# A change to a kernel

A Trainium2 kernel in raw Bass. Each change is traced through the code before it is run; then its result is given, and at the end why.

## The inputs

From the reference program:

~~~python
D_MODEL = 1024
BATCH = 1
SEQ = 256
DEPTH = 1
ATT_HEADS = 8
ATT_KV_HEADS = 2
ATT_HEAD_DIM = 64
ATT_GROUP = ATT_HEADS // ATT_KV_HEADS
WINDOW = 128
BLOCK = 128
ML_HEADS = 4
ML_HEAD_DIM = 128
ML_CHUNK = 64
CONV_WIDTH = 4
MEM_LEN = 256
X_HEADS = 4
X_HEAD_DIM = 128
N_GROUPS = 4
EXPERTS_PER_GROUP = 8
N_EXPERTS = N_GROUPS * EXPERTS_PER_GROUP
TOP_K = 2
D_EXPERT = 512
MOE_BLOCK = 128
EPS = 1e-6
ATT_Q = ATT_HEADS * ATT_HEAD_DIM
ATT_KV = ATT_KV_HEADS * ATT_HEAD_DIM
ML_W = ML_HEADS * ML_HEAD_DIM
MIX_WIDTH = ATT_Q + ML_W
IN_SPLITS = [ATT_Q, ATT_KV, ATT_KV, 2 * ML_W, ML_W, ML_W, 2 * ML_HEADS]
IN_COLS = sum(IN_SPLITS)
IN_OFFSETS = [int(v) for v in np.cumsum(IN_SPLITS)[:-1]]
DEPTH_2 = 2
N_MIXERS = 4
D_FF = 2816
REL_BUCKETS = 32
REL_MAX_DIST = 2048
REL_HEADS = 8
A_HEADS = 8
A_HEAD_DIM = D_MODEL // A_HEADS
IDX_HEADS = 8
IDX_DIM = 64
TOPK_MAX = 256
Q_BLOCK = 128
A_IN = 3 * D_MODEL + IDX_HEADS * IDX_DIM + IDX_DIM + IDX_HEADS
B_CHUNK = 128
B_GROUPS = 8
def setup_inputs(seed=0):
    out = dict(first_inputs(seed))
    for name, value in second_inputs(seed + 1).items():
        if name != "x":
            out[name + "_2"] = value
    return out
def setup_inputs(seed=0):
    import zlib
    import numpy as np
    out = dict(_drawn_inputs(seed))
    spreads = {}
    factors = {'norm_cross': 8.0,
     'norm_mem': 4.162,
     'b_router_group': 16.131,
     'b_router_expert': 4.452,
     'b_b_in_2': 4.06,
     'b_ln_g_2': 3.416,
     'b_ln_b_2': 8.0,
     'norm_ffn': 3.106,
     'b_b_sp_2': 3.334}
    for name, (base, spread) in spreads.items():
        noise = np.random.default_rng([zlib.crc32(name.encode()), seed]).standard_normal(out[name].shape)
        drawn = base * np.exp(spread * noise) if base else spread * noise
        out[name] = __import__('jax').numpy.asarray(drawn.astype(out[name].dtype))
    for name, factor in factors.items():
        out[name] = (out[name] * factor).astype(out[name].dtype)
    return out
~~~

## The kernel

This version passes the check below. Parts that the changes do not touch are left out, as marked.

~~~python
import itertools
import numpy as np
import concourse.bass as bass
from concourse import mybir
from contextlib import ExitStack
F32 = mybir.dt.float32
F32R = mybir.dt.float32r
I32 = mybir.dt.int32
ALU = mybir.AluOpType
ACT = mybir.ActivationFunctionType
AX = mybir.AxisListType
NEG = -1.0e30
# ... lines 13 to 18 left out
CONST_AT = {"ident": (0, 128), "upper": (128, 512), "eye": (640, 512), "causal": (1152, 512),
            "iota": (1664, 32), "ones": (1696, 128), "alibi": (1828, 2048), "places": (3876, 256),
            "before": (4132, 32), "slot": (4164, 8), "ranks": (4172, 128), "odd": (4300, 64)}
CONST_W = 4364
KEPT_W = 1828
# ... lines 24 to 30 stand in the diff
def shape_constants():
    p = np.arange(128)[:, None]
    s = np.arange(256)[None, :]
# ... lines 34 to 37 left out
    put("ident", np.eye(128))
    put("upper", np.stack([(p + 128 * j) <= s for j in range(2)], 1).astype(np.float32))
# ... lines 40 to 61 left out
    def up(self, name):
        assert name not in self.now, name
        self.n += self.step
        self.now[name] = self.n
        return self.sem, self.step
    def at(self, name):
        assert not self.known or name in self.known, name
        return self.sem, self.known.get(name, self.step)
# ... lines 70 to 73 left out
def weight_parts():
    parts, stage = [], {}
# ... lines 76 to 84 left out
    def ffn(name, i, j):
# ... lines 86 to 115 left out
    rows, columns = ((0, 0), (512, 0)), ((0, 0), (0, 512))
# ... lines 117 to 151 left out
def split_plan(order, more_at):
    buffer, left, after, extra = {}, {}, {}, {}
# ... lines 154 to 160 left out
        after[j] = None
# ... lines 162 to 165 left out
PLACES = {"ua": ((5672, 4096),), "ub": ((38472, 4096),), "uc": ((42568, 4096),), "ud": ((46664, 4096),),
          "ue": ((9768, 4096),), "uf": ((13864, 2048), (50760, 2048)), "ug": ((20008, 4096),), "uh": ((24104, 4096),),
          "ui": ((28200, 4096),), "uj": ((15912, 4096),)}
OPEN = tuple(PLACES)
# ... lines 170 to 172 left out
STEADY = tuple(n for n in OPEN if n not in SPLITS)
RINGS = {"w0": "ua", "w1": "ua", "w2": "ue", "w3": "ue", "w4": "uf"}
def expert_places(first, n):
    at, oldest = {}, list(OPEN)
    for x in range(n):
        some = OPEN if x < n - 20 else STEADY if x < n - len(LAST) else LAST
        at[first + x] = next(p for p in oldest if p in some)
        oldest.remove(at[first + x])
# ... lines 181 to 187 stand in the diff
class Kernel:
    def __init__(self, nc, ctx, a, out, counts):
        self.nc, self.a, self.out = nc, a, out
# ... lines 191 to 195 left out
        self.first, self.memory, self.cross, self.moe, self.f0, self.A, self.f1, self.f2, self.B, self.f3, self.end = [
            Stage(make, n) for n in STAGES]
        self.rest = Stage(make, "rest")
        self.w_hi, self.w_lo, self.w_used = make("w_hi"), make("w_lo"), make("w_used")
        self.d = {n: make("d_" + n, 16) for n in LANDINGS}
        self.parts, self.at = weight_parts()
        first, f0 = self.at["moe"], self.at["f0"]
# ... lines 203 to 205 left out
        self.lands = place
        self.before_it, last = {}, {}
# ... lines 208 to 212 left out
        self.expert = range(first, f0)
# ... lines 214 to 216 left out
        self.buffer, self.left, self.after, self.extra = split_plan(split, self.at["a_out"])
        for x in range(SPLIT):
            self.left[f0 + x] = max(i for i in self.expert if place[i] in SPLITS)
        at = self.place
        self.cst = at("cst", 0, KEPT_W)
        self.gcol = at("gcol", 1832, 128)
        self.rows = at("rows", 1960, 128)
# ... lines 224 to 230 left out
        self.PS = ctx.enter_context(nc.psum_tensor("PS", [128, 4096], F32))
        self.xn_d = nc.dram_tensor("xn_d", (256, 1024), F32, kind="Internal").ap()
        self.y_d = nc.dram_tensor("y_d", (512, 1024), F32, kind="Internal").ap()
        self.toep = nc.dram_tensor("toep", (8, 128, 512), F32, kind="Internal").ap()
        self.ident, self.iota, self.ones = [self.const(n) for n in ("ident", "iota", "ones")]
        late = self.cst[:, CONST_AT["eye"][0]:CONST_AT["eye"][0] + LATE_W]
        self.late, self.places, self.before, self.slot = late, late[:, 0:256], late[:, 256:288], late[:, 288:296]
        self.ranks, self.odd = late[:, 296:424], late[:, 424:488]
        self.upper = self.const("upper").rearrange("p (j s) -> p j s", j=2)
# ... lines 240 to 245 left out
        self.mx, self.dn, self.esk, self.lf, self.gi, self.ga = [tiny(16) for _ in range(6)]
# ... lines 247 to 258 left out
        self.mem, self.memg = here("mem", 4096, 2, 1024), here("memg", 6144, 2, 1024)
        self.xs1 = here("xs1", 8192, 2, 1024)
        self.gmem = here("gmem", 18464, 1024)
# ... lines 262 to 271 left out
        self.crow, self.sel = here("crow", 13344, 256)[0:4, :], here("sel", 13600, 512)[0:4, :]
# ... lines 273 to 279 left out
        self.warm = here("warm", 20512, 128)
# ... lines 281 to 287 left out
        self.hT_ = here("hTs", 1536, 4, 128)
# ... lines 289 to 291 left out
        self.gfin = here("gfin", 13344, 1024)
        self.Z, self.none = here("Z", 5120, 4, 32), at("none", 4912, 64)
        self.rt, self.both = here("rt", 6080, 2, 36), here("both", 5248, 2, 32, dtype=F32R)
        self.lists2 = at("ints2", 4976, 64, dtype=I32)
        self.six2, self.gix2 = self.lists2[:, 0:32], self.lists2[:, 32:64]
        self.wr, self.wrg_flat = here("wr", 20512, 8, 36), at("wrg", 4648, 384)
        self.wrg = self.wrg_flat[:, 0:288].rearrange("p (k n) -> p k n", n=36)
        self.xgT = (here("xgT0", 4096, 8, 128), here("xgT1", 5120, 8, 128))
        self.Rk, self.H = at("Rk", 4136, 4, 128, dtype=F32R), at("H", 4648, 2, 128)
        self.rest_Rk, self.H0 = here("rest_Rk", 5120, 4, 128, dtype=F32R), here("H0", 5632, 2, 128)
        self.odp, self.odg = here("odp", 5888, 4, 16, dtype=F32R), here("odg", 5952, 4, 32)
        self.o12p = here("o12p", 20512, 4, 16)
        self.wk = here("wk", 20512, 4, 2, 32)
        self.ints, self.tok = here("ints", 20776, 72, dtype=I32), here("tok", 20848, 16)
        self.gseat = here("gseat", 20864, 32)
        self.rseat, self.most = self.gseat[:, 16:32], self.ints[:, 64:65]
        self.upper_r = at("upper_r", 4136, 2, 256, dtype=F32R)
        self.xcol = (at("xcol0", 16936, 4, 256), at("xcol1", 18984, 4, 256))
        self.yr = here("yr", 2048, 2, 1024)
        self.rest_x, self.gs = at("rest_x", 17960, 1024), at("gs", 18984, 512)
        self.od = at("od", 19496, 2, 4, 32, dtype=F32R)
        self.yy = [here(f"yy{x}", 1024 * x, 1024) for x in range(4)]
# ... lines 314 to 316 left out
        self.hT = (here("hTh", 2048, 22, 256, dtype=F32R), here("hTl", 7680, 22, 256, dtype=F32R))
        self.xg_ = here("xg_", 18864, 2, 1024)
        self.gain = self.xtmp.rearrange("p a b -> p (a b)")
# ... lines 320 to 322 left out
        self.qi, self.ki, self.ki2 = here("qi", 6144, 4, 256), here("ki", 7168, 256), here("ki2", 7424, 256)
# ... lines 324 to 352 left out
    def bank(self, b, n=512, o=0):
        return self.PS[:, b * 512 + o:b * 512 + o + n]
    def gate_bank(self, m, h, c, t):
        return 4 + 2 * t + c % 2 if m is self.f0 else 4 - h + 2 * (c % 2) + t
    def col(self, name, k=0, n=1):
        o = GAIN[name] + k
        return self.gcol[:, o:o + n]
# ... lines 360 to 365 left out
    def expert_rows(self, i, n, x):
        o = 1024 * (n % 2) + 512 * x
        return self.unit_half(i, n // 2)[:, o:o + 512]
# ... lines 369 to 372 left out
    def pieces(self, i):
# ... lines 374 to 390 left out
def fill_places(sp, k, some):
    for place, h in some:
        i = k.at["moe"] + OPEN.index(place)
        for ready in opened(k, place, h):
            sp.wait_ge(*ready)
        load_half(sp, k, i, h, k.landing(i).up((i, int((place, 1 - h) in FILL[0:FILL.index((place, h))]))))
def load_part(sp, k, i):
# ... lines 398 to 400 left out
    if i in k.expert:
# ... lines 402 to 408 left out
        else:
            sp.dma_start(k.units[k.lands[i]][0], k.part_in(i)).then_inc(*k.landing(i).up((i, 1)))
        return
    if j is not None:
        sp.wait_ge(*(k.w_used if j in k.expert else k.w_lo).at(j))
# ... lines 414 to 419 left out
def split_hi(s, k, i):
    if i is None:
        return
    if k.left[i] is not None:
        s.wait_ge(*k.w_used.at(k.left[i]))
    s.wait_ge(*k.landing(i).at(i))
    s.activation(k.pieces(i)[0], k.raw(i), ACT.Copy).then_inc(*k.w_hi.up(i))
# ... lines 427 to 462 left out
def add_rows(v, k, m, name, t, nn, b, scale=None):
# ... lines 464 to 470 left out
def enter_half(pe, k, m, t, nn, h, xg=None):
# ... lines 472 to 475 left out
        mm = pe.transpose(k.bank(entry_bank(h, t, nn), 128, 128 * j), src[:, t, o:o + 128], k.ident)
    mm.then_inc(*m.pe.up(f"xt{t}.{nn}"))
def enter_tensor(pe, k, m, t, h, xg=None):
    for nn in T:
        enter_half(pe, k, m, t, nn, h, xg)
def enter_gain(v, k, m, t, nn, ready, landed=None, gain=None, xg=None, x=None):
# ... lines 482 to 487 left out
def enter_high(s, k, m, t, h, xt=None, halves=T):
    for nn in halves:
        s.wait_ge(*m.pe.at(f"xt{t}.{nn}"))
        s.activation((k.XT if xt is None else xt)[0][:, 4 * nn:4 * nn + 4, 128 * t:128 * t + 128],
                     k.bank(entry_bank(h, t, nn)).rearrange("p (k i) -> p k i", k=4), ACT.Copy).then_inc(
            *m.s.up(f"xh{t}.{nn}"))
def enter_scalar(s, k, m, t, h, ready, xg=None):
# ... lines 495 to 502 left out
        mm = pe.transpose(k.bank(nn, 128, 128 * j), k.X[:, t, o:o + 128], k.ident)
# ... lines 504 to 520 left out
def enter_squares(s, k, m, t, ready, xg=None):
# ... lines 522 to 524 left out
def enter_low(v, k, m, t, h, xt=None, halves=T):
    for nn in halves:
        hi, lo = [x[:, 4 * nn:4 * nn + 4, 128 * t:128 * t + 128] for x in (k.XT if xt is None else xt)]
        v.wait_ge(*m.s.at(f"xh{t}.{nn}"))
        v.tensor_tensor(lo, k.bank(entry_bank(h, t, nn)).rearrange("p (k i) -> p k i", k=4), hi.bitcast(F32),
                        ALU.subtract).then_inc(*m.v.up(f"xl{t}.{nn}"))
# ... lines 531 to 543 left out
def load_gain(g, k, m, row, used):
    g.wait_ge(*used)
    g.dma_start(k.gain, row.rearrange("(a n) -> a n", a=1).broadcast_to([128, 1024])).then_inc(
        *k.d["gain"].up(m.name))
def first_rows(pe, k, m, i, h):
    def rows(t, k0, k1):
# ... lines 550 to 584 left out
        for nn in T:
# ... lines 586 to 649 left out
def warm(pe, k, left, right, b, n):
    for _ in range(n):
        pe.matmul(k.bank(b, 128), lhsT=left, rhs=right, start=True, stop=True)
def first_tensor(pe, k):
    m, PS, bank, XT, MT, M = k.first, k.PS, k.bank, k.XT, k.MT, k.memory
    pe.wait_ge(*m.v.at("warm"))
    warm(pe, k, k.warm, k.warm, 4, 4)
    pe.wait_ge(*k.d["ident"].at("ident"))
    pe.wait_ge(*k.d["gmix"].at("gmix"))
    pe.transpose(bank(5, 8), k.rows[64:72, :], k.ident[64:72, 64:72]).then_inc(*m.pe.up("gcol"))
    pe.wait_ge(*m.v.at("gcol"))
    for x in range(8):
        mm = pe.transpose(PS[:, 3072 + 128 * x:3200 + 128 * x], k.col("mix", x).broadcast_to([128, 128]), k.ident)
    mm.then_inc(*m.pe.up("gmix"))
# ... lines 664 to 682 left out
    for p in T:
        pe.wait_ge(*m.v.at(f"xl1.{p}"))
        opening(1, 4 * p, 4 * p + 4).then_inc(*k.w_used.up(i + p))
# ... lines 686 to 692 stand in the diff
    pe.wait_ge(*m.v.at("diag1"))
    for t in T:
        mm = pe.matmul(bank(3, 128, 128 * t), lhsT=k.ones, rhs=k.diag[:, t, :], start=True, stop=True)
    mm.then_inc(*m.pe.up("rb"))
    pe.wait_ge(*m.v.at("gc"))
# ... lines 698 to 710 left out
        mm = pe.transpose(bank(3, 8, 256 + 8 * t), k.gT[0:8, 128 * t:128 * t + 128], k.ident[0:8, 0:8])
# ... lines 712 to 746 left out
        mm = pe.matmul(bank(7, 128, 128 * t), lhsT=k.ones, rhs=k.diagm[:, t, :], start=True, stop=True)
# ... lines 748 to 764 left out
    pe.wait_ge(*k.d["cst"].at("cst"))
    for j in T:
        pe.matmul(PS[0:4, 3584:3840], lhsT=gi3[:, j, 0:4], rhs=k.eye[:, j, :], start=j == 0, stop=False)
        mm = pe.matmul(PS[0:4, 3584:3840], lhsT=nlf[:, j, :], rhs=k.upper[:, j, :], start=False, stop=j == 1)
    mm.then_inc(*m.pe.up("crow"))
    rows = [(2, 0, 0, 512), (3, 1, 0, 512)]
# ... lines 771 to 774 left out
    pe.wait_ge(*k.d["sel"].at("sel"))
    for h in range(4):
        mm = pe.matmul(PS[:, 2048 + 256 * h:2304 + 256 * h], lhsT=k.sel[:, 128 * h:128 * h + 128], rhs=k.crow,
                       start=True, stop=True)
# ... lines 779 to 791 left out
        mm = pe.matmul(PS[:, 256 * h:256 * h + 256], lhsT=k.cv[:, h, 128:256], rhs=k.cv[:, 4 + h, :], start=True,
                       stop=True)
# ... lines 794 to 921 left out
    for nn in T:
# ... lines 923 to 927 left out
    for nn in columns:
# ... lines 929 to 935 left out
def first_vector(v, k):
    m, PS, bank, XT, M, c = k.first, k.PS, k.bank, k.XT, k.memory, k.cross
    i = k.at["in"]
    v.memset(k.warm, 0.0).then_inc(*m.v.up("warm"))
    v.memset(k.mhalf, -0.5)
    def scaled(t):
        for nn in T:
            enter_gain(v, k, m, t, nn, k.d[f"x{t}"].at(t), m.pe.at("gmix"), PS[:, 3072:4096], k.xs1)
    v.wait_ge(*m.pe.at("gcol"))
    v.tensor_copy(k.col("mix", 0, 8), bank(5, 8)).then_inc(*m.v.up("gcol"))
# ... lines 946 to 954 left out
    enter_low(v, k, m, 1, 0)
# ... lines 956 to 958 left out
    for t in T:
        v.wait_ge(*m.g.at(f"rs{t}"))
        v.tensor_scalar(k.diag[:, t, :], k.ident, k.rstd[:, t:t + 1], None, ALU.mult).then_inc(*m.v.up(f"diag{t}"))
# ... lines 962 to 968 stand in the diff
    for t in T:
        for nn in T:
            enter_gain(v, k, M, t, nn, k.d["mem"].at("mem"), k.d["gmem"].at("gmem"), k.gmem, k.memg, k.mem)
    enter_low(v, k, M, 0, MEM_BANKS, k.MT)
# ... lines 973 to 989 left out
    v.tensor_tensor(gi3, bank(3, 16, 256).rearrange("p (t g) -> p t g", t=2),
                    k.bgate.unsqueeze(1).broadcast_to([128, 2, 8]), ALU.add).then_inc(*m.v.up("gi"))
    v.wait_ge(*m.v.at("gi"))
    v.scalar_tensor_tensor(ga3, fpre, -1.0, fpre, ALU.mult, ALU.max).then_inc(*m.v.up("ga"))
    v.tensor_scalar(lf3, fpre, 0.0, None, ALU.min).then_inc(*m.v.up("lf0"))
    for t in T:
        v.wait_ge(*M.g.at(f"rs{t}"))
        v.tensor_scalar(k.diagm[:, t, :], k.ident, k.rstdm[:, t:t + 1], None, ALU.mult).then_inc(*m.v.up(f"diagm{t}"))
# ... lines 998 to 1032 left out
        v.tensor_scalar(k.cv[:, b, :], k.qkT[:, b, 1:257], k.col("convw", b), k.col("convb", b), ALU.mult,
                        ALU.add).then_inc(*m.v.up(f"cv{b}.0"))
        for j in range(1, 4):
            v.wait_ge(*m.v.at(f"cv{b}.{j - 1}"))
            v.scalar_tensor_tensor(k.cv[:, b, :], k.qkT[:, b, 1 + j:257 + j], k.col("convw", 8 * j + b), k.cv[:, b, :],
                                   ALU.mult, ALU.add).then_inc(*m.v.up(f"cv{b}.{j}"))
    def conv_in(name, last, b):
        v.wait_ge(*columns_done(k, m, last, name, b % 4))
# ... lines 1041 to 1155 left out
    enter_low(v, k, c, 1, CROSS_BANKS, halves=(0,))
    split_lo(v, k, k.after[i + 3])
    enter_low(v, k, c, 1, CROSS_BANKS, halves=(1,))
# ... lines 1159 to 1202 left out
    v.tensor_tensor(k.wrg, k.wr, wide(k.col("ffn", 0, 8), 8, 36), ALU.mult).then_inc(*k.moe.v.up("wrg"))
    split_lo(v, k, k.after[i])
    low(1)
    for nn in T:
# ... lines 1207 to 1212 left out
def first_scalar(s, k):
    m, PS, bank, a, XT, M, c = k.first, k.PS, k.bank, k.a, k.XT, k.memory, k.cross
# ... lines 1215 to 1246 left out
    s.wait_ge(*m.v.at("ga"))
# ... lines 1248 to 1261 left out
    def turned(t, b, n0):
        s.wait_ge(*m.pe.at(f"pt{t}.{n0}"))
        s.activation(k.pT[:, n0:n0 + 8, :].rearrange("p a b -> p (a b)"), PS[:, 512 * b:512 * b + 1024],
                     ACT.Copy).then_inc(*m.s.up(f"pT{t}.{n0}"))
# ... lines 1266 to 1275 left out
    s.activation(k.crow, PS[0:4, 3584:3840], ACT.Copy).then_inc(*m.s.up("crow"))
# ... lines 1277 to 1296 left out
    for n in range(3):
        s.wait_ge(*m.pe.at(f"st{n}"))
        s.activation(k.pT[:, 4 * n:4 * n + 4, :].rearrange("p a b -> p (a b)"), bank(TURNED[n]), ACT.Copy).then_inc(
            *m.s.up(f"sT{n}"))
    s.wait_ge(*M.g.at("rs1"))
    for t in T:
        s.activation(k.vc[:, t, :], bank(2 + t), ACT.Copy, scale=k.rstdm[:, t:t + 1]).then_inc(*m.s.up(f"vc{t}"))
    split_hi(s, k, k.after[i + 13])
    split_hi(s, k, k.after[i + 14])
    for t in T:
        s.wait_ge(*m.pe.at(f"at{t}"))
        s.activation(XT[0][:, 0:4, 128 * t:128 * t + 128], bank(2 + t).rearrange("p (k i) -> p k i", k=4),
                     ACT.Copy).then_inc(*m.s.up(f"ah{t}"))
# ... lines 1310 to 1318 left out
    for t in T:
        s.wait_ge(*m.pe.at(f"ht{t}"))
        s.activation(XT[0][:, 4:8, 128 * t:128 * t + 128], bank(2 + t).rearrange("p (k i) -> p k i", k=4),
                     ACT.Copy).then_inc(*m.s.up(f"hh{t}"))
# ... lines 1323 to 1329 left out
    def row(t):
        s.wait_ge(*(k.w_used.at(i + 1) if t else c.pe.at("q0")))
        s.activation(k.qrow[:, t, :], bank(t), ACT.Copy).then_inc(*c.s.up(f"q{t}"))
    row(0)
    split_hi(s, k, k.after[i])
    s.wait_ge(*k.d["toep"].at("toep"))
    s.activation(k.upper_r, k.upper, ACT.Copy).then_inc(*k.moe.s.up("upper"))
# ... lines 1337 to 1345 left out
    def high(t):
        s.wait_ge(*c.pe.at(f"o{t}"))
        s.activation(XT[0][:, 0:4, 128 * t:128 * t + 128], bank(t).rearrange("p (h s) -> p h s", h=4),
                     ACT.Copy).then_inc(*c.s.up(f"oh{t}"))
    high(0)
    s.wait_ge(*c.pe.at("pt1"))
    s.activation(k.pcT[:, 1].rearrange("p a b -> p (a b)"), PS[:, 3072:4096], ACT.Copy).then_inc(*c.s.up("pT1"))
    high(1)
    moe_squares(s, k, 0)
    for nn in T:
        plain_copy(s, k, 0, nn)
    half_squares(s, k, 0)
def first_gpsimd(g, k):
    m, a, M, c = k.first, k.a, k.memory, k.cross
# ... lines 1360 to 1366 stand in the diff
                           ("bre", k.brout[:, 4:36], a["b_router_expert"].broadcast_to([128, 32]))):
        g.dma_start(dst, src).then_inc(*k.d["b"].up(name))
    enter_gpsimd(g, k, m)
    g.wait_ge(*m.pe.at("gc"))
    g.dma_start(k.alibi_flat, a["cst"][:, KEPT_W:KEPT_W + 2048]).then_inc(*k.d["b"].up("alibi"))
    g.dma_start(k.attg, a["norm_att_out"].broadcast_to([128, 512])).then_inc(*k.d["ga"].up("ga"))
    g.wait_ge(*m.s.at("frow"))
    g.dma_start(k.toep, k.frow.unsqueeze(1).broadcast_to([8, 128, 512])).then_inc(*k.d["toep"].up("toep"))
    g.dma_start(k.mlg, a["norm_ml_out"].broadcast_to([128, 512])).then_inc(*k.d["gl"].up("gl"))
    enter_gpsimd(g, k, M, k.rstdm)
    g.wait_ge(*m.pe.at("sc1"))
    g.dma_start(k.sel, a["hot"][32:36]).then_inc(*k.d["sel"].up("sel"))
    g.wait_ge(*m.pe.at("pt1.8"))
    g.dma_start(k.gcross, a["norm_cross"].broadcast_to([128, 1024])).then_inc(*k.d["gc"].up("gc"))
    g.wait_ge(*m.pe.at("crow"))
    g.dma_start(k.late, a["cst"][:, LATE_AT:LATE_AT + LATE_W]).then_inc(*k.d["late"].up("late"))
# ... lines 1383 to 1385 left out
    g.dma_start(k.wr[:, :, 0:4], a["w_router_group"][0].rearrange("(k p) n -> p k n", p=128)).then_inc(
        *k.d["wr"].up("wrg"))
    g.dma_start(k.wr[:, :, 4:36], a["w_router_expert"][0].rearrange("(k p) n -> p k n", p=128)).then_inc(
# ... lines 1389 to 1394 left out
def first_sync(sp, k):
    a = k.a
    sp.dma_start(k.cst[:, 0:128], a["cst"][:, 0:128]).then_inc(*k.d["ident"].up("ident"))
    sp.dma_start(k.X[:, 0, :], a["x"][0, 0:128, :]).then_inc(*k.d["x0"].up(0))
# ... lines 1399 to 1402 left out
    sp.dma_start(k.X[:, 1, :], a["x"][0, 128:256, :]).then_inc(*k.d["x1"].up(1))
    load_part(sp, k, 2)
    ones = CONST_AT["iota"][0]
    sp.dma_start(k.cst[:, ones:KEPT_W], a["cst"][:, ones:KEPT_W]).then_inc(*k.d["ones"].up("ones"))
    load_part(sp, k, 3)
    sp.dma_start(k.gmem, a["norm_mem"].broadcast_to([128, 1024])).then_inc(*k.d["gmem"].up("gmem"))
    sp.dma_start(k.mem, a["mem"][0].rearrange("(t p) n -> p t n", p=128)).then_inc(*k.d["mem"].up("mem"))
    load_part(sp, k, 4)
    sp.dma_start(k.cst[:, 128:ones], a["cst"][:, 128:ones]).then_inc(*k.d["cst"].up("cst"))
    for i in range(5, k.at["moe"]):
        load_part(sp, k, i)
def moe_tensor(pe, k):
    m, bank = k.moe, k.bank
# ... lines 1416 to 1426 left out
        mm = pe.matmul(bank(t, 32), lhsT=k.upper_r[:, j, 128 * t:128 * t + 128], rhs=k.both[:, j, :],
                       start=False, stop=t == 0)
# ... lines 1429 to 1439 left out
    pe.wait_ge(*k.d["late"].at("late"))
    pe.wait_ge(*m.s.at("upper"))
# ... lines 1442 to 1479 left out
        mm = pe.matmul(k.bank(2, 16), lhsT=k.Rk[:, q, :], rhs=k.odp[:, q, :], start=q == 0, stop=q == 3)
# ... lines 1481 to 1484 left out
        mm = pe.matmul(k.bank(3, 32), lhsT=k.Rk[:, q, :].bitcast(F32), rhs=k.odg[:, q, :], start=q == 0, stop=q == 3)
    mm.then_inc(*m.pe.up("gates"))
def slots_tensor(pe, k, m, od, p):
    pe.wait_ge(*m.v.at(p + "Rk"))
    out = k.bank(1, 2 * od.shape[3]).rearrange("p (n x) -> p n x", n=2)
# ... lines 1490 to 1502 stand in the diff
        half_product(pe, k, i, 0, b, left, first, final)
        pe.wait_ge(*k.landing(i).at((i, 1)))
    else:
        pe.wait_ge(*k.landing(i).at((i, 1)))
        half_product(pe, k, i, 0, b, left, first, final)
    half_product(pe, k, i, 1, b, left, first, final).then_inc(*k.w_used.up(i))
def experts_tensor(pe, k):
    m, bank = k.moe, k.bank
    def turn_h(j):
        pe.wait_ge(*m.v.at(f"pr{j}"))
        for x in range(4):
            mm = pe.transpose(bank(1, 128, 128 * x), k.hr_[:, 128 * x:128 * x + 128], k.ident)
        mm.then_inc(*m.pe.up(f"ht{j}"))
    def wide_part(kind, j, p, b):
# ... lines 1517 to 1531 stand in the diff
            pe.wait_ge(*m.s.at(f"xc{j}.0g"))
# ... lines 1533 to 1538 stand in the diff
        wide_part("gate", j, 1, 0)
        if j == 0:
# ... lines 1541 to 1548 stand in the diff
        if j:
            pe.wait_ge(*m.v.at(f"PT{j - 1}"))
            for nn in T:
                combine(j - 1, nn)
        if j < 15:
            if j == 0:
                pe.wait_ge(*m.v.at("gseat"))
            tokens_in(pe, k, j + 1)
        wide_part("up", j, 1, 1)
    f, i = k.f0, k.at["f0"]
    def rows(t, k0, k1):
        for kk in range(k0, k1):
            mm = rows_of(pe, bank(k.gate_bank(f, 0, 0, t)), k.XT, kk, t, k.weights(i + kk // 4), kk % 4, 0, 512, kk == 0,
# ... lines 1562 to 1571 stand in the diff
    d = k.at["down", 15][1]
    pe.wait_ge(*k.d["end2"].at(d))
# ... lines 1574 to 1588 stand in the diff
    pe.wait_ge(*f.v.at("xl1.0"))
    pe.wait_ge(*m.s.at("x1.0"))
    rows(1, 0, 2)
    enter_half(pe, k, f, 1, 1, 0)
    rows(1, 2, 4).then_inc(*k.w_used.up(i))
    pe.wait_ge(*k.w_lo.at(i + 1))
    pe.wait_ge(*f.v.at("xl0.1"))
    rows(0, 4, 8)
    pe.wait_ge(*f.v.at("xl1.1"))
    rows(1, 4, 8).then_inc(*k.w_used.up(i + 1))
def moe_vector(v, k):
    m, bank = k.moe, k.bank
# ... lines 1601 to 1632 left out
    def parted(t):
        v.tensor_copy(one[:, t, 0:1], best[:, t, 0:1]).then_inc(*m.v.up(f"one{t}"))
        v.wait_ge(*m.v.at(f"one{t}"))
        v.match_replace(hit[:, t], one[:, t], el[:, t], FOUND).then_inc(*m.v.up(f"first{t}"))
        v.wait_ge(*m.v.at(f"first{t}"))
# ... lines 1638 to 1647 left out
    v.wait_ge(*k.d["late"].at("late"))
# ... lines 1649 to 1663 left out
    v.tensor_copy(k.most, k.df[:, 4:5]).then_inc(*m.v.up("most"))
    v.tensor_tensor(k.gx, k.rt[:, :, 0:4], groups[:, :, 0:1].broadcast_to([128, 2, 4]), ALU.subtract).then_inc(
# ... lines 1666 to 1668 left out
    v.tensor_tensor(k.xgT[0][:, 0:4, :], bank(2).rearrange("p (k i) -> p k i", k=4), wide(k.col("ffn", 0, 4), 4, 128),
                    ALU.mult).then_inc(*m.v.up("xc0.0g"))
# ... lines 1671 to 1687 left out
def slots_ranks(v, k, m, ready, ranks, out, p=""):
    v.wait_ge(*ready)
    v.tensor_tensor(out, ranks.unsqueeze(1).broadcast_to([128, 4, 128]), wide(k.rk, 4, 128), ALU.is_equal).then_inc(
# ... lines 1691 to 1707 left out
def seats_second(v, k, j):
    v.wait_ge(*k.moe.pe.at(f"xt{j}.1g"))
    v.tensor_tensor(k.xgT[j % 2][:, 4:8, :], k.bank(3).rearrange("p (k i) -> p k i", k=4),
                    wide(k.col("ffn", 4, 4), 4, 128), ALU.mult).then_inc(*k.moe.v.up(f"xc{j}.1g"))
# ... lines 1712 to 1722 left out
def experts_vector(v, k):
    m, bank = k.moe, k.bank
# ... lines 1725 to 1728 left out
    def low(j, nn):
        o = slice(512 * nn, 512 * nn + 512)
        v.wait_ge(*m.s.at(f"yh{j}.{nn}"))
        v.scalar_tensor_tensor(k.y[1][:, o], bank(2 + nn), k.gseat[:, j:j + 1], k.y[0][:, o].bitcast(F32), ALU.mult,
                               ALU.subtract).then_inc(*m.v.up(f"yl{j}.{nn}"))
# ... lines 1734 to 1736 left out
    v.tensor_copy(k.gseat, k.bank(3, 32)).then_inc(*m.v.up("gseat"))
    v.wait_ge(*m.v.at("lists"))
    v.wait_ge(*m.v.at("gseat"))
    for j in PAIRS:
# ... lines 1741 to 1746 stand in the diff
        if j < 14:
            tokens_out(v, k, j + 2)
        v.wait_ge(*m.s.at(f"si{j}"))
        v.wait_ge(*k.w_used.at(k.at["up", j][1]))
# ... lines 1751 to 1779 stand in the diff
        enter_low(v, k, f, t, 0, halves=(1,))
    split_lo(v, k, c)
    split_lo(v, k, k.after[a])
def gates_vector(v, k):
# ... lines 1784 to 1790 left out
    v.tensor_scalar(g1, e1, 1.0, None, ALU.add).then_inc(*m.v.up("ga"))
    v.wait_ge(*m.v.at("ga"))
    v.reciprocal(g1, g1).then_inc(*m.v.up("gb"))
    v.wait_ge(*m.v.at("gb"))
    v.tensor_tensor(g1, g1, g2, ALU.mult).then_inc(*m.v.up("gc"))
    v.wait_ge(*m.v.at("gc"))
    v.tensor_tensor(e1, e1, g1, ALU.mult).then_inc(*m.v.up("gd"))
def moe_scalar(s, k):
    m, PS = k.moe, k.PS
# ... lines 1800 to 1813 left out
def experts_scalar(s, k):
    m, bank = k.moe, k.bank
    s.wait_ge(*m.v.at("gseat"))
    def high(j, nn):
        s.wait_ge(*k.w_used.at(k.at["down", j][nn]))
        if j:
            s.wait_ge(*m.pe.at(f"c{j - 1}"))
        s.activation(k.y[0][:, 512 * nn:512 * nn + 512], bank(2 + nn), ACT.Copy,
                     scale=k.gseat[:, j:j + 1]).then_inc(*m.s.up(f"yh{j}.{nn}"))
    def turned(j):
        s.wait_ge(*m.pe.at(f"ht{j}"))
        if j:
            s.wait_ge(*k.w_used.at(k.at["down", j - 1][1]))
        s.activation(k.hT_.rearrange("p k i -> p (k i)"), bank(1), ACT.Copy).then_inc(*m.s.up(f"hc{j}"))
# ... lines 1828 to 1833 stand in the diff
        s.activation(k.sg, bank(0), ACT.Silu, scale=k.rseat[:, j:j + 1]).then_inc(*m.s.up(f"si{j}"))
        if j:
            high(j - 1, 0)
            high(j - 1, 1)
        if j < 15:
            seats_first(s, k, j + 1)
    f, (a, b, c) = k.f0, range(k.at["f0"], k.at["f0"] + SPLIT)
    def residual(t, nn):
        s.wait_ge(*f.v.at(f"xg{t}.{nn}"))
        s.activation(k.X[:, t, 512 * nn:512 * nn + 512], bank(4 + 2 * t + nn), ACT.Copy).then_inc(*m.s.up(f"x{t}.{nn}"))
    def split_high(x):
        s.wait_ge(*(k.landing(a) if x else k.d["halff"]).at(a))
# ... lines 1846 to 1859 stand in the diff
    enter_high(s, k, f, 0, 0, halves=(1,))
    split_hi(s, k, c)
    enter_high(s, k, f, 1, 0, halves=(1,))
    residual(1, 1)
    split_hi(s, k, k.after[a])
def moe_gpsimd(g, k):
# ... lines 1866 to 1877 stand in the diff
    xT = k.yr[:, 1, :]
    pe.wait_ge(*k.moe.v.at("xc0.0g"))
    pe.wait_ge(*k.moe.s.at("xc0.1g"))
# ... lines 1881 to 1915 left out
        for nn in T:
# ... lines 1917 to 1921 left out
def rest_vector(v, k):
    m, bank = k.rest, k.bank
    xT, odd = k.yr[:, 1, :], k.df[:, 0:4]
    v.wait_ge(*k.d["gn"].at("gn"))
    v.wait_ge(*k.d["uj"].at((k.at["moe"] + OPEN.index("uj"), 1)))
# ... lines 1927 to 1958 left out
def rest_scalar(s, k):
    m = k.rest
    for t in T:
        s.wait_ge(*m.v.at(f"xg{t}"))
        s.activation(k.xsm[:, t, :], k.xsm[:, t, :], ACT.Copy, scale=k.rstd[:, t:t + 1]).then_inc(*m.s.up(f"xn{t}"))
# ... lines 1964 to 1968 left out
def rest_gpsimd(g, k):
    m = k.rest
    g.dma_start(k.gffn, k.a["norm_ffn"].broadcast_to([128, 1024])).then_inc(*k.d["gn"].up("gn"))
    g.dma_start(k.y_d, k.a["zero"].broadcast_to([512, 1024])).then_inc(*k.d["zero"].up("zero"))
    g.wait_ge(*k.d["zero"].at("zero"))
    for t in T:
        g.wait_ge(*m.s.at(f"xn{t}"))
    g.dma_start(k.xn_d.rearrange("(t p) n -> p t n", p=128), k.xsm).then_inc(*k.d["xn"].up("xn"))
    g.wait_ge(*k.d["xn"].at("xn"))
# ... lines 1978 to 2049 left out
def ffn_tensor(pe, k, m, i, h, nxt):
# ... lines 2051 to 2059 left out
    for c in range(1, 11):
# ... lines 2061 to 2067 left out
        late = m is k.f0 and c == 1
# ... lines 2069 to 2135 left out
        for nn in range(2):
# ... lines 2137 to 2158 left out
    m, PS, XT, bank = k.A, k.PS, k.XT, k.bank
# ... lines 2160 to 2164 left out
        mm = pe.matmul(bank(3, 128, 128 * t), lhsT=k.ones, rhs=k.diag[:, t, :], start=True, stop=True)
# ... lines 2166 to 2169 left out
        mm = cols_of(pe, k, 2, XT, kk, k.weights(i + 4), kk, 0, 72, kk == 0, kk == 7)
# ... lines 2171 to 2184 left out
        mm = pe.transpose(bank(3, 8, 8 * t), k.ki[64:72, 128 * t:128 * t + 128], k.ident[64:72, 64:72])
# ... lines 2186 to 2248 left out
        nn = p // 2
# ... lines 2250 to 2270 left out
def a_vector(v, k, nxt):
    m, PS, XT, bank = k.A, k.PS, k.XT, k.bank
# ... lines 2273 to 2293 left out
    v.tensor_tensor(k.ki[0:72, :], PS[0:72, 1024:1280], k.rb[0:72, :], ALU.mult).then_inc(*m.v.up("ki"))
# ... lines 2295 to 2297 left out
    rel = k.La
# ... lines 2299 to 2402 left out
    for nn in T:
# ... lines 2404 to 2418 left out
def a_scalar(s, k, nxt):
    m, PS, XT = k.A, k.PS, k.XT
# ... lines 2421 to 2434 left out
    def high(t):
        s.wait_ge(*m.pe.at(f"o{t}"))
        s.activation(XT[0][:, :, 128 * t:128 * t + 128],
                     PS[:, 1024 * t:1024 * t + 1024].rearrange("p (h s) -> p h s", h=8), ACT.Copy).then_inc(
            *m.s.up(f"oh{t}"))
# ... lines 2440 to 2483 left out
    m, bank, XT = k.B, k.bank, k.XT
# ... lines 2485 to 2495 left out
        mm = pe.matmul(bank(3, 128, 128 * t), lhsT=k.ones, rhs=k.diagb[:, t, :], start=True, stop=True)
# ... lines 2497 to 2543 left out
    m, bank = k.B, k.bank
# ... lines 2545 to 2660 left out
def b_scalar(s, k, nxt):
# ... lines 2662 to 2679 left out
    def high(n):
        s.wait_ge(*m.v.at(f"y{n}"))
        s.activation(k.yT[0][:, 4 * n:4 * n + 4, :], k.uT[:, 4 * n:4 * n + 4, :], ACT.Copy).then_inc(*m.s.up(f"yh{n}"))
# ... lines 2683 to 2698 left out
def b_gpsimd(g, k):
    m, a = k.B, k.a
    g.wait_ge(*k.f2.v.at("x1.1"))
    g.dma_start(k.wsp, a["b_w_sp_2"][0].rearrange("g t s -> t g s")).then_inc(*k.d["wsp"].up("wsp"))
    for n, src in enumerate((a["b_b_in_2"][0, 0:3072], a["b_ln_g_2"][0], a["b_ln_b_2"][0])):
        g.dma_start(k.rows[24 * n:24 * n + 24, :], src.rearrange("(c p) -> c p", p=128)).then_inc(*k.d["bcol"].up(n))
    g.dma_start(k.bv, a["b_b_in_2"][:, 3072:6144].broadcast_to([128, 3072])).then_inc(*k.d["bv"].up("bv"))
    enter_gpsimd(g, k, m)
    g.wait_ge(*m.pe.at("xt1.1"))
    g.dma_start(k.bsp, a["b_b_sp_2"].rearrange("o c s -> o (c s)").broadcast_to([128, 1024])).then_inc(
# ... lines 2709 to 2714 left out
def tensor_program(pe, k):
# ... lines 2716 to 2719 left out
    most = pe.value_load(k.most[0:1, :])
# ... lines 2721 to 2726 left out
    ffn_tensor(pe, k, k.f0, k.at["f0"], 0, k.A)
# ... lines 2728 to 2732 left out
def vector_program(v, k):
# ... lines 2734 to 2737 left out
    most = v.value_load(k.most[0:1, :])
# ... lines 2739 to 2759 left out
def scalar_program(s, k):
# ... lines 2761 to 2774 left out
    s.wait_ge(*k.f3.v.at("x0.1"))
    s.activation(k.junke[:, 0, :], k.X[:, 0, :], ACT.Square, accum_out=k.ss[:, 0:1]).then_inc(*m.s.up("sq0"))
    for nn, total in enumerate((k.ss, k.ss2)):
        o = slice(512 * nn, 512 * nn + 512)
        s.wait_ge(*k.f3.v.at(f"x1.{nn}"))
# ... lines 2780 to 2783 left out
    s.activation(k.xg_[:, 1, 512:1024], k.xg_[:, 1, 512:1024], ACT.Copy, scale=k.rstd[:, 1:2]).then_inc(
# ... lines 2785 to 2787 left out
def gpsimd_program(g, k):
# ... lines 2789 to 2799 left out
    load_gain(g, k, k.f2, a["norm_g_2"][1, 0], k.f1.v.at("xg1.1"))
    enter_gpsimd(g, k, k.f2)
    load_gain(g, k, k.B, a["norm_g_2"][1, 1], k.f2.v.at("xg1.1"))
    b_gpsimd(g, k)
    enter_gpsimd(g, k, k.f3)
    load_gain(g, k, k.end, a["final_g_2"], k.f3.v.at("xg1.1"))
    enter_gpsimd(g, k, k.end)
def sync_program(sp, k):
    first_sync(sp, k)
    fill_places(sp, k, FILL)
# ... lines 2810 to 2816 stand in the diff
        sp.wait_ge(*k.end.v.at(f"out{t}"))
        sp.dma_start(k.out[0, 128 * t:128 * t + 128, 0:c1], k.xg_[:, t, 0:c1]).then_inc(*k.d["out"].up(t))
    sp.wait_ge(*k.d["out"].at(1))
# ... lines 2820 to 2844 left out
def kernel(**inputs):
    import concourse.bacc as _bacc
    from concourse.bass_utils import run_bass_kernel_spmd as _run
    cst, hot = shape_constants()
    arrays = {"in_" + name: np.ascontiguousarray(inputs[name]) for name in _NAMES}
    arrays.update(in_cst=cst, in_hot=hot, in_zero=np.zeros((1, 1024), np.float32), in_wt=packed_weights(inputs))
# ... lines 2851 to 2859 left out
~~~

## The check

Each version is built for the chip and then run in the instruction-level simulator with its race detector on. The run must end, and the outputs must be finite and agree with the reference within bounds. A version can fail by a data race, a semaphore race, a deadlock, NaN or inf, wrong values, a read of memory that it has not written, or a refusal by the build. The simulator fills memory that was never written with NaN and refuses most reads of bytes that still belong to an earlier tile. The race detector takes semaphore waits and drains, with what follows from them, as order. Queue order serves between TensorE's matmuls and transposes, except in the row-tile case below; on another engine it does not order a compute instruction's write after an earlier compute instruction's read, whatever the distance. It also counts as data races, when nothing orders them, two engines on one PSUM bank and 32-partition quadrant, reads included; two matmuls from different row tiles of one tiling mode into one bank and quadrant; and two Pool instructions in which different Q7 cores both read or both write the same 16 partitions, the cores being counted from each operand's start partition. A wait on an engine's compute instruction covers its earlier compute instructions. Most reads of SBUF or PSUM bytes last written under another tensor's name are refused, padding included.

## Change 1, to the kernel above

~~~diff
--- before.py
+++ after.py
@@ -24,7 +24,7 @@
 LATE_AT, LATE_W = 3876, 488
 SEATS = 64
 PAIRS = range(16)
-GAIN = {"convb": 0, "convw": 8, "ffn": 40, "mix": 64}
+GAIN = {"convb": 0, "convw": 8, "ffn": 40, "fin": 48, "f0": 56, "mix": 64}
 T = range(2)
 def head_at(n):
     return 2 * (n % 4) + n // 4
@@ -181,7 +181,7 @@
         oldest.append(at[first + x])
     return at, sorted(RINGS, key=lambda p: (oldest.index(RINGS[p]), p))
 STAGES = ("first", "memory", "cross", "moe", "f0", "A", "f1", "f2", "B", "f3", "end")
-LANDINGS = ("ident", "cst", "rows", "x0", "x1", "rel", "ones", "mem", "b", "toep", "sel", "gmix", "gmem", "ga", "gl", "gc", "late", "gf", "gn", "gcn", "wr", "xn", "zero", "bt", "ki",
+LANDINGS = ("ident", "cst", "rows", "x0", "x1", "rel", "ones", "mem", "b", "toep", "sel", "gmix", "gmem", "ga", "gl", "gc", "late", "gn", "gcn", "wr", "xn", "zero", "bt", "ki",
             "wsp", "bsp", "bcol", "bv", "gain", "out", "out2", "w0", "half0", "half1", "end0", "end1", "end2", "halff", "ua", "ub", "uc", "ud", "ue", "uf", "ug", "uh", "ui", "uj", "w1", "w2", "w3", "w4",
             "rest_xg", "rest_u", "rest_w", "rest_yd", "rest_yy")
 A0 = 32296
@@ -686,7 +686,7 @@
     pe.wait_ge(*m.v.at("xg1.1"))
     pe.wait_ge(*k.d["rows"].at("convw"))
     pe.wait_ge(*k.d["gcn"].at("gcn"))
-    pe.transpose(bank(7, 48), k.rows[0:48, :], k.ident[0:48, 0:48]).then_inc(*m.pe.up("gc"))
+    pe.transpose(bank(7, 64), k.rows[0:64, :], k.ident[0:64, 0:64]).then_inc(*m.pe.up("gc"))
     pe.wait_ge(*k.d["rel"].at("hot"))
     pe.matmul(PS[0:8, 3072:3584], lhsT=k.rtab[0:32, :], rhs=k.hot, start=True, stop=True).then_inc(*m.pe.up("frow"))
     pe.wait_ge(*k.d["ones"].at("ones"))
@@ -962,7 +962,9 @@
     v.tensor_scalar(k.rh, k.rstd, 0.5, None, ALU.mult).then_inc(*m.v.up("rh"))
     split_lo(v, k, k.after[i])
     v.wait_ge(*m.pe.at("gc"))
-    v.tensor_copy(k.gcol[:, 0:48], bank(7, 48)).then_inc(*m.v.up("gc"))
+    v.tensor_copy(k.gcol[:, 0:64], bank(7, 64)).then_inc(*m.v.up("gc"))
+    v.wait_ge(*m.v.at("gc"))
+    v.tensor_tensor(k.col("f0", 0, 8), k.col("f0", 0, 8), k.col("fin", 0, 8), ALU.mult).then_inc(*m.v.up("gcf"))
     split_lo(v, k, k.after[i + 1])
     v.wait_ge(*m.pe.at("rb"))
     v.tensor_copy(k.rb1, bank(3, 256)).then_inc(*m.v.up("rb"))
@@ -1360,7 +1362,9 @@
     g.dma_start(k.rtab[0:32, :], a["rel_table_2"]).then_inc(*k.d["rel"].up("rtab"))
     g.dma_start(k.hot, a["hot"][0:32]).then_inc(*k.d["rel"].up("hot"))
     g.wait_ge(*k.landing(1).at(1))
-    g.dma_start(k.rows[40:48, :], a["norm_ffn"][0].rearrange("(k p) -> k p", p=128)).then_inc(*k.d["gcn"].up("gcn"))
+    g.dma_start(k.rows[40:48, :], a["norm_ffn"][0].rearrange("(k p) -> k p", p=128)).then_inc(*k.d["gcn"].up("ffn"))
+    g.dma_start(k.rows[48:56, :], a["norm_final"].rearrange("(k p) -> k p", p=128)).then_inc(*k.d["gcn"].up("fin"))
+    g.dma_start(k.rows[56:64, :], a["norm_g_2"][0, 0].rearrange("(k p) -> k p", p=128)).then_inc(*k.d["gcn"].up("gcn"))
     for name, dst, src in (("sink", k.sink, a["att_sinks"].broadcast_to([128, 8])),
                            ("bgate", k.bgate, a["b_gates"].broadcast_to([128, 8])),
                            ("brg", k.brout[:, 0:4], a["b_router_group"].broadcast_to([128, 4])),
@@ -1490,13 +1494,15 @@
     for q in range(4):
         mm = pe.matmul(out, lhsT=k.rest_Rk[:, q, :], rhs=od[:, q], start=q == 0, stop=q == 3)
     mm.then_inc(*m.pe.up(p + "slots"))
+def chunk_product(pe, k, i, n, b, left, first, final):
+    for x in T:
+        o = slice(64 * x, 64 * x + 64)
+        mm = pe.matmul(k.PS[o, 512 * b:512 * b + 512], lhsT=left[:, n, o], rhs=k.expert_rows(i, n, x),
+                       start=first and n == 0, stop=final and n == 3)
+    return mm
 def half_product(pe, k, i, h, b, left, first, final):
-    for n in (2 * h, 2 * h + 1):
-        for x in T:
-            o = slice(64 * x, 64 * x + 64)
-            mm = pe.matmul(k.PS[o, 512 * b:512 * b + 512], lhsT=left[:, n, o], rhs=k.expert_rows(i, n, x),
-                           start=first and n == 0, stop=final and n == 3)
-    return mm
+    chunk_product(pe, k, i, 2 * h, b, left, first, final)
+    return chunk_product(pe, k, i, 2 * h + 1, b, left, first, final)
 def unit_product(pe, k, i, b, left, first, final):
     if i in k.halved:
         pe.wait_ge(*k.d[f"end{k.halved.index(i)}"].at(i))
@@ -1517,15 +1523,19 @@
         unit_product(pe, k, k.at[kind, j][p], b, k.xgT[j % 2][:, 4 * p:4 * p + 4], p == 0, p == 1)
     def down(j, nn):
         unit_product(pe, k, k.at["down", j][nn], 2 + nn, k.hT_, True, True)
-    def combine(j, nn):
-        for x, ready in ((0, m.s.at(f"yh{j}.{nn}")), (1, m.v.at(f"yl{j}.{nn}"))):
-            pe.wait_ge(*ready)
+    def spread(name, b, x0):
+        for x in range(4):
+            mm = pe.transpose(bank(b, 128, 128 * x), k.col(name, x0 + x).broadcast_to([128, 128]), k.ident)
+        mm.then_inc(*m.pe.up(f"{name}{x0}"))
+    def combine(j, nn, pieces=T):
+        for x in pieces:
+            pe.wait_ge(*(m.v.at(f"yl{j}.{nn}") if x else m.s.at(f"yh{j}.{nn}")))
             for t in T:
                 mm = pe.matmul(bank(4 + 2 * t + nn), lhsT=k.PT[j % 2][:, 128 * t:128 * t + 128],
                                rhs=k.y[x][:, 512 * nn:512 * nn + 512], start=False, stop=(j, x) == (15, 1), skip_group_check=True)
                 if (j, x) == (15, 1):
                     mm.then_inc(*m.pe.up(f"c{t}.{nn}"))
-        if j < 15 and nn:
+        if j < 15 and nn and 1 in pieces:
             mm.then_inc(*m.pe.up(f"c{j}"))
     for j in PAIRS:
         if j:
@@ -1533,6 +1543,9 @@
             pe.wait_ge(*m.s.at(f"si{j - 1}"))
             wide_part("gate", j, 0, 0)
             turn_h(j - 1)
+        if j == 15:
+            spread("fin", 2, 0)
+            spread("fin", 3, 4)
         pe.wait_ge(*(m.v if j else m.s).at(f"xc{j}.1g"))
         if j == 0:
             pe.wait_ge(*m.s.at("xp1.1"))
@@ -1541,8 +1554,18 @@
             seats_tensor(pe, k)
         if j:
             pe.wait_ge(*m.s.at(f"hc{j - 1}"))
-            for nn in T:
-                down(j - 1, nn)
+            if j == 15:
+                pe.wait_ge(*m.s.at("fin4"))
+            down(j - 1, 0)
+            if j == 15:
+                spread("f0", 1, 0)
+                pe.wait_ge(*m.s.at("si15"))
+                spread("f0", 0, 4)
+            down(j - 1, 1)
+        if j == 15:
+            pe.wait_ge(*m.v.at("PT14"))
+            combine(14, 0)
+            pe.wait_ge(*m.v.at("gain0"))
         wide_part("up", j, 0, 1)
         if j == 15:
             continue
@@ -1562,10 +1585,9 @@
                          kk == 7)
         return mm
     wide_part("up", 15, 1, 1)
-    pe.wait_ge(*m.v.at("PT14"))
-    combine(14, 0)
+    combine(14, 1, (0,))
     turn_h(15)
-    combine(14, 1)
+    combine(14, 1, (1,))
     pe.wait_ge(*m.s.at("hc15"))
     pe.wait_ge(*m.v.at("PT15"))
     down(15, 0)
@@ -1574,15 +1596,15 @@
     half_product(pe, k, d, 0, 3, k.hT_, True, True)
     combine(15, 0)
     pe.wait_ge(*k.landing(d).at((d, 1)))
-    half_product(pe, k, d, 1, 3, k.hT_, True, True).then_inc(*k.w_used.up(d))
+    chunk_product(pe, k, d, 2, 3, k.hT_, True, True)
     enter_half(pe, k, f, 0, 0, 0)
+    chunk_product(pe, k, d, 3, 3, k.hT_, True, True).then_inc(*k.w_used.up(d))
     enter_half(pe, k, f, 1, 0, 0)
-    warm(pe, k, k.ones, k.upper[:, 0, 0:128], 1, 3)
-    combine(15, 1)
     pe.wait_ge(*f.v.at("xl0.0"))
     pe.wait_ge(*m.s.at("x0.0"))
     pe.wait_ge(*k.w_lo.at("f0"))
     rows(0, 0, 2)
+    combine(15, 1)
     pe.wait_ge(*k.w_lo.at(i))
     rows(0, 2, 4)
     enter_half(pe, k, f, 0, 1, 0)
@@ -1741,6 +1763,12 @@
         places(j)
         if j:
             low(j - 1, 0)
+            if j == 15:
+                v.wait_ge(*m.pe.at("xt15.1g"))
+                for nn in T:
+                    v.wait_ge(*m.pe.at(f"f0{4 * nn}"))
+                    copied = v.tensor_copy(k.gain[:, 512 * nn:512 * nn + 512], bank(1 - nn))
+                copied.then_inc(*m.v.up("gain0"))
             low(j - 1, 1)
         if j < 15:
             seats_second(v, k, j + 1)
@@ -1751,29 +1779,25 @@
         if j:
             v.wait_ge(*m.pe.at(f"ht{j - 1}"))
         v.scalar_tensor_tensor(k.hr_, bank(1), k.rseat[:, j:j + 1], k.sg, ALU.mult, ALU.mult).then_inc(*m.v.up(f"pr{j}"))
-        if j == 15:
-            v.wait_ge(*k.d["gf"].at("gf"))
-            v.wait_ge(*k.d["gain"].at("f0"))
-            v.tensor_tensor(k.gain, k.gain, k.gfin, ALU.mult).then_inc(*m.v.up("gain"))
     f, (a, b, c) = k.f0, range(k.at["f0"], k.at["f0"] + SPLIT)
     def entered(t, nn):
         o = slice(512 * nn, 512 * nn + 512)
-        v.wait_ge(*m.v.at("gain"))
+        v.wait_ge(*m.v.at("gain0"))
         v.wait_ge(*m.pe.at(f"c{t}.{nn}"))
         v.tensor_tensor(k.xg_[:, t, o], bank(4 + 2 * t + nn), k.gain[:, o], ALU.mult).then_inc(*f.v.up(f"xg{t}.{nn}"))
     def split_low(x):
         h, l = [y[:, HALVES[x]] for y in k.pieces(a)]
         v.wait_ge(*k.w_hi.at(a if x else "f0"))
         v.tensor_tensor(l, k.raw(a)[:, HALVES[x]], h.bitcast(F32), ALU.subtract).then_inc(*k.w_lo.up(a if x else "f0"))
+    split_low(0)
     low(15, 0)
+    split_low(1)
     entered(0, 0)
     entered(1, 0)
-    split_low(0)
+    enter_low(v, k, f, 0, 0, halves=(0,))
     low(15, 1)
-    enter_low(v, k, f, 0, 0, halves=(0,))
-    split_low(1)
+    enter_low(v, k, f, 1, 0, halves=(0,))
     entered(0, 1)
-    enter_low(v, k, f, 1, 0, halves=(0,))
     entered(1, 1)
     split_lo(v, k, b)
     for t in T:
@@ -1828,6 +1852,11 @@
     for j in PAIRS:
         if j:
             turned(j - 1)
+        if j == 15:
+            s.wait_ge(*k.w_used.at(max(i for i in k.expert if k.lands[i] == "uc")))
+            for nn in T:
+                s.wait_ge(*m.pe.at(f"fin{4 * nn}"))
+                s.activation(k.gfin[:, 512 * nn:512 * nn + 512], bank(2 + nn), ACT.Copy).then_inc(*m.s.up(f"fin{4 * nn}"))
         s.wait_ge(*k.w_used.at(k.at["gate", j][1]))
         if j:
             s.wait_ge(*m.v.at(f"pr{j - 1}"))
@@ -1846,14 +1875,14 @@
         s.activation(k.pieces(a)[0][:, HALVES[x]], k.raw(a)[:, HALVES[x]], ACT.Copy).then_inc(
             *k.w_hi.up(a if x else "f0"))
     turned(15)
-    high(15, 0)
     s.wait_ge(*k.w_used.at(k.left[a]))
     split_high(0)
+    high(15, 0)
+    split_high(1)
     residual(0, 0)
+    enter_high(s, k, f, 0, 0, halves=(0,))
+    residual(1, 0)
     high(15, 1)
-    enter_high(s, k, f, 0, 0, halves=(0,))
-    split_high(1)
-    residual(1, 0)
     enter_high(s, k, f, 1, 0, halves=(0,))
     split_hi(s, k, b)
     residual(0, 1)
@@ -1866,12 +1895,7 @@
     m = k.moe
     enter_gpsimd(g, k, m)
 def experts_gpsimd(g, k):
-    m = k.moe
     g.wait_ge(*k.d["toep"].at("toep"))
-    load_gain(g, k, k.f0, k.a["norm_g_2"][0, 0], m.pe.at("xt15.1g"))
-    g.wait_ge(*k.w_used.at(max(i for i in k.expert if k.lands[i] == "uc")))
-    g.dma_start(k.gfin, k.a["norm_final"].rearrange("(a n) -> a n", a=1).broadcast_to([128, 1024])).then_inc(
-        *k.d["gf"].up("gf"))
 ROUNDS = [(b, e, 32 * b + e) for b in T for e in range(32)]
 def rest_tensor(pe, k):
     m, bank = k.rest, k.bank
@@ -2810,7 +2834,8 @@
     moe_settled(sp, k)
     with sp.If(sp.value_load(k.most[0:1, :]) > SEATS):
         rest_sync(sp, k)
-    for i in range(k.at["moe"] + len(OPEN), len(k.parts)):
+    last, f0 = k.at["down", 15][1], k.at["f0"]
+    for i in (*range(k.at["moe"] + len(OPEN), last), f0, last, *range(f0 + 1, len(k.parts))):
         load_part(sp, k, i)
     for t in T:
         c1 = (1024, 512)[t]
~~~

### Trace

1. The diff, in order.
- GAIN gains "fin" at 48 and "f0" at 56; the "gf" landing goes.
- The bank 7 transpose widens to 64 columns. The gcol copy widens, and `gcf` multiplies the f0 columns by the fin columns.
- Two more DMAs fill rows 48:56 and 56:64 on "gcn".
- `chunk_product` splits `half_product`.
- `spread` writes banks 2, 3, 1 and 0 at j == 15. `combine` takes pieces, and the 14 combines and `combine(15, 1)` move.
- Vector copies banks 1 and 0 to `k.gain` and reorders its tail. Scalar fills `k.gfin` and reorders its tail. The two gpsimd gain DMAs go.
- Sync loads f0 before the last expert part.

2. Rows and columns. Rows 40:48, 48:56 and 56:64 are three DMAs, each adding 16 to one semaphore. "gcn" is now the third name, so its value needs all three increments; the Trainium skill's DMA page warns only about a smaller count that a later DMA could fill. Rows 0:40 still come under "convw". The output has 64 columns in bank 7. The copy writes gcol 0:64, while "mix" is at 64:72, so nothing is clobbered. `gcf` waits "gc" on its own engine before it reads. Both sources are 1-D of 1024, giving 8 by 128. This closes.

3. Values. `spread("fin", 2, 0)` transposes a column broadcast along the free dimension, so out[i, j] = col[j]: bank 2 holds gains 0..511 and bank 3 holds 512..1023. Scalar copies bank(2 + nn) to gfin[512nn:]. For f0, x0 = 0 goes to bank 1 and x0 = 4 to bank 0, and Vector copies bank(1 - nn). The names are "f00" and "f04" on both sides. gain equals norm_g_2 times norm_final, as before. PE sees `gcf` through its much later waits on Vector.

4. Is bank 3 still being read when `spread("fin", 3, 4)` is issued? It stands before the wait on xc15.1g, and seats_second(15) reads bank 3. In Vector's iteration 14 the order is seats_second(15), then pr14. PE's turn_h(14) just above waits pr14, which covers xc15.1g and low(13, 1). Scalar's high(13, ·) precedes seats_first(15) in its iteration 14, and the PE wait on xc15.0g precedes gate 15. Both banks are free. down(14, 0) then waits "fin4", which covers both Scalar reads.

5. Banks 1 and 0. Bank 1 held the turned h14, read by hc14, which PE has awaited. Bank 0 held gate 15, read by si15, which is awaited before `spread("f0", 0, 4)`. up(15, 0) rewrites bank 1 only after "gain0". Bank 0 is next touched by the f0 entry, also later.

6. Do the j = 15 waits form a cycle?
- Scalar: turned(14), w_used of uc's last part, fin0, fin4, si15, high(14, 0), high(14, 1).
- PE: gate 15.0, turn_h(14), spreads, gate 15.1, down(14, 0) after fin4, f00, si15, f04, down(14, 1), combine(14, 0), gain0.
- Vector: low(14, 0), copies, low(14, 1).
Each wait points to something earlier. The one open term is uc's last part: it has to be used no later than gate 15.1. LAST and SPLITS are left out, so that index cannot be formed. No printed line shows the cycle.

7. Gain storage. Vector's write to k.gain waits xt15.1g, the wait that the old DMA had. gfin lies at 45640..46664 if `here` adds A0, inside uc at 42568..46664, and Scalar waits uc's last use as gpsimd did. `entered` waits gain0. The gfin and gain increments are engine-attached.

8. y buffers. combine(14, 1) is split. Its second piece carries "c14", since 1 is in pieces. high(15, 0) waits c14, so y[0] is free, and low(15, 0) follows yh15.0, so y[1] is free. hT_ still holds h14 until turned(15), which waits down(14, 1) used.

9. Tail order.
- Scalar: turned(15), w_used(left[a]), split_high(0), high(15, 0), split_high(1), residual(0, 0), enter_high 0, residual(1, 0), high(15, 1), enter_high 1.
- Vector: split_low(0), low(15, 0), split_low(1), entered(0, 0), entered(1, 0), enter_low 0, low(15, 1), enter_low 1, entered(0, 1).
- PE: combine(15, 0), chunk 2, xt0.0, chunk 3 with w_used(d), xt1.0, rows(0, 0, 2), combine(15, 1).
high(15, 1) needs w_used(d), which needs xg0.0, and that precedes it. rows needs xl0.0 and x0.0, both before high(15, 1) and low(15, 1). combine(15, 1) needs only those two. left[a] is the last expert part in a SPLITS place. STEADY excludes those places in the last 20 parts up to LAST's, and LAST is unseen. No cycle follows from the print.

10. PSUM in the tail. rows(0, ..) writes gate_bank(f0, 0, 0, 0) = bank 4 after x0.0 and xl0.0. combine(15, 1) writes banks 5 and 7, while residual(1, 0) reads 6. Chunk 3 writes bank 3 between transposes. The entry-bank rule is left out, but the old code issued both half-0 entries before bank 3 had to be read, and the new one does likewise.

11. Can enter_high(0) write XT while chunk 3 still reads? xt0.0 formerly followed the whole of d and now precedes chunk 3. hT_ is at 33832..34344 if `here` adds A0. XT's address is left out, as is d's place. If XT filled ud (46664..50760) and d sat there, half 0 would write quarters 0 and 2, while chunk 3 reads quarter 3. Chunks 0 to 2 complete before xt0.0, since PE matmuls complete in order. No collision is shown.

12. Loads. f0 now goes before `last`. f0's load waits the last user of its ring place; RINGS is sorted oldest first over ua, ue and uf, so that user is not d. Everything up to down(15, 0) runs without `last`. Then `last` is issued, and PE waits end2 for it. Halves use "halff" against "end2", which are separate semaphores.

13. Weighing: the riskiest new access is the bank 3 spread ahead of xc15.1g, closed by the pr14 wait in turn_h(14). What remains rests on left-out placement tables (uc, LAST, XT), where a hang or a race is possible but not indicated. The forecast is that the version passes.

Verdict before the run: it passes the check (chance of passing: 80 in 100).

### Result

The version failed with a data race.

~~~text
RaceCondition: Single-core race (core 0)
WRITE(xg__161) without proper synchronization with prior op READ(ints_132) which is Pool_sequencer instruction #40, but this WRITE is only synchronized with Pool_sequencer instructions through #39.
Prior Instruction I-16760 :  PL TensorLoad wait:S[s_moe_vector]>=32 out=[R[Pool_tmp_load_ints_132_16759]] in=[dt.int32@ints_132_set+64:[[72, 1], [1, 1]]] 
Current Instruction I-13474 : DVE TensorTensor wait:S[s_moe_tensor]>=81 out=[dt.float32@xg__161_set+1536:[[2048, 128], [1, 512]]] in=[dt.float32@PS_set+3584:[[4096, 128], [1, 512]], dt.float32@xtmp_53_set+512:[[1024, 128], [1, 512]]] op=AluOpType.mult  update:S[s_f0_vector]++1
~~~

## Trying a fix

The message names Pool's `TensorLoad` of `ints` column 64, `k.most`, and Vector's product into `xg_` from column 1536, which is `entered(1, 1)`. `xg_` starts at 18864, so that write covers 20400..20912, and `k.most` lies at 20776 + 64 = 20840. Pool's load is sequencer instruction 40, and Vector is ordered only after 39. Before the change, the gain and gfin DMAs of `experts_gpsimd`, likely issued after that load, raised semaphores which Vector awaited before `entered`. Removing both DMAs and the waits on "gf" and "gain" cut the only printed path from this load to Vector. A Pool signal issued after the load has to return. A small DMA from `experts_gpsimd` to private DRAM gives it without refilling gain or gfin. The other engines' loads still reach Vector through the landings, products and activations behind `c1.1`.

~~~diff
--- before.py
+++ after.py
@@ -233,4 +233,5 @@
         self.y_d = nc.dram_tensor("y_d", (512, 1024), F32, kind="Internal").ap()
         self.toep = nc.dram_tensor("toep", (8, 128, 512), F32, kind="Internal").ap()
+        self.told = nc.dram_tensor("told", (1, 1024), F32, kind="Internal").ap()
         self.ident, self.iota, self.ones = [self.const(n) for n in ("ident", "iota", "ones")]
         late = self.cst[:, CONST_AT["eye"][0]:CONST_AT["eye"][0] + LATE_W]
@@ -1799,4 +1800,5 @@
     enter_low(v, k, f, 1, 0, halves=(0,))
     entered(0, 1)
+    v.wait_ge(*k.d["gain"].at("f0"))
     entered(1, 1)
     split_lo(v, k, b)
@@ -1897,4 +1899,5 @@
 def experts_gpsimd(g, k):
     g.wait_ge(*k.d["toep"].at("toep"))
+    g.dma_start(k.told, k.a["zero"]).then_inc(*k.d["gain"].up("f0"))
 ROUNDS = [(b, e, 32 * b + e) for b in T for e in range(32)]
 def rest_tensor(pe, k):
~~~

Pool's DMA follows its register load if `experts_gpsimd` stands where the old DMAs did their ordering, and Vector awaits its 16 counts before `entered(1, 1)`. The gain semaphore keeps its old order, since the next gain load waits for `xg1.1` of f0. The private DRAM row is touched by nothing else. The left-out Pool program and a second lost order, or a fault in the reordered tail that this race hid, remain the risks; a pass is likelier. Chance of passing: 80 in 100.

The patched version passed the check.

The pass confirms that a Pool signal issued after the load, awaited before `entered(1, 1)`, was what was missing; the patched version was not run on a chip. It cures the fault at the price of a DMA whose data nobody reads. The place of `experts_gpsimd` after the load was a guess at left-out lines, which the pass supports. The forecast's "the next gain load waits for `xg1.1` of f0" also rests on one: the first printed load is that of f2.

## Why change 1 failed

A write needs a semaphore path from an earlier read of the same bytes on another engine; the message says that synchronization with the read is missing here, and the Trainium skill's overview says that engines synchronise only through semaphores. Vector's waits on "gf" and "gain" protected these lines. What remained, Vector's own `gain0` and TensorE's `c1.1`, carries nothing from Pool's load. On a chip a late Pool could take a wrong count; whether it can be that late is unclear (not run).

The trace in hindsight. Step 7 stopped short. It says "Vector's write to k.gain waits xt15.1g, the wait that the old DMA had", which is true, but it follows only the waits in front of the deleted DMAs. The waits behind them, Vector's on "gf" and "gain", were never listed, although step 1 notes that the two gpsimd DMAs go.

The print shows more. `entered` took its gain only after those landings, through Vector's own "gain" product, so they were a path from Pool. TensorE, Vector and sync each do a `value_load` of `k.most[0:1, :]`, and `rest_gpsimd` suggests that Pool branches on it too. The `here` places of `ints` and `xg_` show the overlap.

Step 10 closes the bank 3 entry question by likeness to the old code, which proves nothing, though no run blamed it. Step 13 named the bank 3 spread as the riskiest access, while the unordered access was an unchanged write that had lost its wait. Its claim that what remains rests on the left-out placement tables was false: the fault came from the deleted waits, which the diff shows. The patched version leaves the spread and the reordered tail as they were, and it passed.

To carry over. When a change deletes a DMA and the waits on its landing, list the later accesses that stood behind those waits, on the waiting engine and on engines that it signals. Ask which earlier conflicting accesses, by the issuing engine or known to it, were ordered only through that landing; register loads from overlaid buffers count as reads.
